# A change to a kernel

A Trainium2 kernel in Tile for eight cores. Each change is traced through the code before it is run; then its result is given, and at the end why.

## The inputs

From the reference program:

~~~python
D_MODEL = 2048
BATCH = 1
SEQ = 512
DEPTH = 1
D_MIX = D_MODEL
CHUNK = 128
SGU_GROUPS = 8
SGU_DIM = (D_MIX // 2) // SGU_GROUPS
SGU_WIDTH = SGU_GROUPS * SGU_DIM
HEAD_DIM = 64
N_Q_HEADS = (D_MIX // 2) // HEAD_DIM
N_KV_HEADS = 2
WINDOW = 128
ATTN_WIDTH = N_Q_HEADS * HEAD_DIM
KV_WIDTH = N_KV_HEADS * HEAD_DIM
IN_WIDTH = 2 * SGU_WIDTH + ATTN_WIDTH + 2 * KV_WIDTH
PEER_HEADS = 8
N_KEYS = 128
N_EXPERTS = N_KEYS * N_KEYS
PEER_TOPK = 16
D_QUERY = 256
EXPERT_BLOCK = 128
EPS = 1e-6
kernel_name = "hybrid_gmlp_swa_sink_peer_block"
_first_inputs = setup_float32
_narrow_inputs = setup_float32
_drawn_inputs = setup_float32
def setup_float32(seed: int = 0) -> dict:
    key = jax.random.key(0)
    ks = jax.random.split(key, 16)
    L = DEPTH
    def nrm(k, shape, scale):
        return jax.random.normal(k, shape, jnp.float32) * scale
    return {
        "x": nrm(ks[0], (BATCH, SEQ, D_MODEL), 1.0),
        "norm1_g": 1.0 + nrm(ks[1], (L, D_MODEL), 0.01),
        "w_in": nrm(ks[2], (L, D_MODEL, IN_WIDTH), D_MODEL ** -0.5),
        "sgu_ln_g": 1.0 + nrm(ks[3], (L, SGU_GROUPS, SGU_DIM), 0.01),
        "sgu_ln_b": nrm(ks[4], (L, SGU_GROUPS, SGU_DIM), 0.01),
        "w_spatial": nrm(ks[5], (L, SGU_GROUPS, CHUNK, CHUNK), CHUNK ** -0.5),
        "b_spatial": 1.0 + nrm(ks[6], (L, SGU_GROUPS, CHUNK), 0.01),
        "attn_sinks": nrm(ks[7], (L, N_Q_HEADS), 0.5),
        "w_out": nrm(ks[8], (L, D_MIX, D_MODEL), D_MIX ** -0.5),
        "norm2_g": 1.0 + nrm(ks[9], (L, D_MODEL), 0.01),
        "w_query": nrm(ks[10], (L, D_MODEL, PEER_HEADS * D_QUERY), D_MODEL ** -0.5),
        "sub_keys": nrm(ks[11], (L, 2, N_KEYS, D_QUERY // 2), (D_QUERY // 2) ** -0.5),
        "expert_down": nrm(ks[12], (L, N_EXPERTS, D_MODEL), D_MODEL ** -0.5),
        "expert_up": nrm(ks[13], (L, N_EXPERTS, D_MODEL), PEER_HEADS ** -0.5),
        "norm_f_g": 1.0 + nrm(ks[14], (D_MODEL,), 0.01),
    }
def setup_float32(seed=0):
    import zlib
    import numpy as np
    out = dict(_first_inputs(seed))
    spreads = {}
    factors = {}
    for name, (base, spread) in spreads.items():
        noise = np.random.default_rng([zlib.crc32(name.encode()), seed]).standard_normal(out[name].shape)
        drawn = base * np.exp(spread * noise) if base else spread * noise
        out[name] = __import__('jax').numpy.asarray(drawn.astype(out[name].dtype))
    for name, factor in factors.items():
        out[name] = (out[name] * factor).astype(out[name].dtype)
    return out
def setup_float32(seed=0):
    out = dict(_narrow_inputs(seed))
    wider = {'norm1_g': 4.32,
     'sgu_ln_g': 7.29,
     'sgu_ln_b': 7.58,
     'b_spatial': 5.83,
     'attn_sinks': 11.51,
     'norm2_g': 3.79,
     'norm_f_g': 6.27}
    for name, times in wider.items():
        mean = out[name].mean()
        out[name] = (mean + times * (out[name] - mean)).astype(out[name].dtype)
    return out
def setup_float32(seed=0):
    import zlib
    import numpy as np
    out = dict(_drawn_inputs(seed))
    spreads = {}
    factors = {}
    for name, (base, spread) in spreads.items():
        noise = np.random.default_rng([zlib.crc32(name.encode()), seed]).standard_normal(out[name].shape)
        drawn = base * np.exp(spread * noise) if base else spread * noise
        out[name] = __import__('jax').numpy.asarray(drawn.astype(out[name].dtype))
    for name, factor in factors.items():
        out[name] = (out[name] * factor).astype(out[name].dtype)
    return out
def setup_inputs():
    return {k: jnp.asarray(v).astype(jnp.bfloat16) for k, v in setup_float32(0).items()}
~~~

## The kernel

This version passes the check below. Parts that the changes do not touch are left out, as marked.

~~~python
from contextlib import ExitStack
import concourse.bass as bass
import concourse.tile as tile
from concourse import mybir
BF = mybir.dt.bfloat16
F32 = mybir.dt.float32
U32 = mybir.dt.uint32
ALU = mybir.AluOpType
ACTF = mybir.ActivationFunctionType
AX = mybir.AxisListType
ALL = ("core_a", "core_b", "hbm")
GROUPS = [list(range(8))]
# ... lines 13 to 29 left out
def kernel(tc, ins, outs):
# ... lines 31 to 35 left out
    wq_d = ins["w_query"][0]
    down_d = ins["expert_down"][0]
    up_d = ins["expert_up"][0]
    pid = nc.sync.partition_id()
    es = ExitStack()
    with es:
# ... lines 42 to 44 left out
        P = es.enter_context(tc.sbuf_pool(name="persist", bufs=1))
        PS = es.enter_context(tc.psum_pool(name="ps", bufs=1))
        def pg(shape=(128, 512), dt=F32, name="pg"):
            return PS.tile(list(shape), dt, name=name, tag="g", bufs=4)
        def pt(shape=(128, 1024), dt=BF, name="pt"):
            return PS.tile(list(shape), dt, name=name, tag="t", bufs=2)
        def pd(shape=(128, 1024), dt=BF, name="pd"):
            return PS.tile(list(shape), dt, name=name, tag="d", bufs=2)
        ident = P.tile([128, 128], BF, name="ident")
        blk1 = P.tile([128, 128], BF, name="blk1")
        half = P.tile([128, 1], F32, name="half")
        dT = [P.tile([128, 16, 128], BF, name=f"dT{i}") for i in range(16)]
        h2T = P.tile([128, 2, 8, 2, 256], BF, name="h2T")
# ... lines 58 to 61 left out
        rbc2 = P.tile([128, 512], BF, name="rbc2")
# ... lines 63 to 65 left out
        A = p1.enter_context(tc.sbuf_pool(name="p1", bufs=1))
# ... lines 67 to 70 left out
        snk = A.tile([128, 2], BF, name="snk")
# ... lines 72 to 75 left out
        wq = A.tile([128, 16, 256], BF, name="wq")
        dns = []
        def load_dn():
# ... lines 79 to 83 left out
            src = down_d[128 * i:128 * (i + 1), :]
            if i in ON_PE:
                nc.sync.dma_start(out=dn, in_=src)
            else:
                for e in range(4):
                    nc.sync.dma_start(out=dn[:, 512 * e:512 * (e + 1)],
# ... lines 90 to 96 stand in the diff
            return i, hf, tp
        def dp_ev(st, eng="a"):
            i, hf, tp = st
            dst = dT[i][:, 8 * hf:8 * hf + 8, :].rearrange("p k e -> p (k e)")
            if eng == "a":
                nc.scalar.copy(dst, tp[:])
            else:
                nc.vector.tensor_copy(dst, tp[:])
        def dpv(i, hf):
            v = dns[i].rearrange("p (e b k) -> p k e b", e=4, k=16)
            nc.vector.transpose(dT[i][:, 8 * hf:8 * hf + 8, :].rearrange("p k (e a) -> p k e a", e=4),
                                v[:, 8 * hf:8 * hf + 8])
        onef = A.tile([128, 128], F32, name="onef")
        oneb = A.tile([128, 128], BF, name="oneb")
# ... lines 111 to 115 left out
        g1T = A.tile([128, 16], F32, name="g1T")
        ss = A.tile([128, 4], F32, name="ss")
        rstd = A.tile([128, 4], F32, name="rstd")
        dg = A.tile([128, 4, 128], BF, name="dg")
        rbc1 = A.tile([128, 512], F32, name="rbc1")
        g2T = A.tile([128, 2], F32, name="g2T")
        wspT = A.tile([128, 128], BF, name="wspT")
        snf = A.tile([128, 2], F32, name="snf")
        vk = A.tile([128, 4, 192], BF, name="vk")
        vg = A.tile([128, 4, 128], BF, name="vg")
        qT = A.tile([128, 512], BF, name="qT")
        ut = A.tile([128, 512], BF, name="ut")
# ... lines 128 to 132 left out
        bst = A.tile([128, 4, 6], F32, name="bst")
        mv = A.tile([128, 4, 2], F32, name="mv")
        rs = A.tile([128, 4], F32, name="rs")
        vn = A.tile([128, 4, 128], BF, name="vn")
        aT = A.tile([128, 512], BF, name="aT")
# ... lines 138 to 144 left out
        dflat = [t[:].rearrange("p k e -> p (k e)") for t in dT]
        xs = [dflat[12 + T] for T in range(4)]
        wi = [dflat[8 + c].rearrange("p (k c) -> p k c", k=4) for c in range(4)]
        junk = dflat[5]
        xT = A0.tile([128, 16, 512], BF, name="xT")
        w_v = w_in.rearrange("(k p) c -> p k c", p=128)
# ... lines 151 to 173 stand in the diff
        nc.gpsimd.affine_select(out=ident[:], in_=ident[:], compare_op=ALU.is_equal, fill=0.0,
                                base=0, pattern=[[-1, 128]], channel_multiplier=1)
        nc.gpsimd.dma_start(out=wsp[:], in_=ins["w_spatial"][0, 0])
        nc.gpsimd.dma_start(out=g2s[:], in_=ins["norm2_g"][:])
        nc.gpsimd.dma_start(out=bsp[:], in_=ins["b_spatial"][0])
        nc.gpsimd.dma_start(out=snk[:], in_=ins["attn_sinks"][:].to_broadcast([128, 2]))
        nc.gpsimd.memset(onef[:], 1.0)
        nc.gpsimd.memset(half[:], -0.5)
        nc.gpsimd.memset(oneb[:], 1.0)
# ... lines 183 to 196 left out
        gfl = ins["norm_f_g"].rearrange("(c n) -> c n", c=8).unsqueeze(1).to_broadcast([8, 16, 256])
        def rsqrt(dst, src, scale):
            nc.gpsimd.tensor_scalar(out=dst, in0=src, scalar1=scale, scalar2=EPS, op0=ALU.mult, op1=ALU.add)
            nc.gpsimd.tensor_tensor(out=dst, in0=dst, in1=half[:, 0:1].to_broadcast([128, dst.shape[-1]]), op=ALU.pow)
        def keep_warm(n, warm=None):
            if warm is None:
                warm = pd((128, 512), F32, name="warm")
            for _ in range(n):
                nc.tensor.matmul(warm[:], zero[:, 0:128], zero[:], start=True, stop=True)
        keep_warm(10)
        smp = pt(name="smp")
        nc.tensor.transpose(smp[:, 0:16], gsm[:], ident[0:16, 0:16])
        nc.vector.tensor_copy(g1T[:], smp[:, 0:16])
# ... lines 210 to 213 left out
        cc = C1.enter_context(tc.collective(replica_groups=GROUPS, sems=8,
                                            shared_outs=[t[:] for t in aTf + bTf + sq8] + [h2T[:]]))
        bT = A0.tile([128, 512], BF, name="bT")
        scr = A0.tile([1, 8], BF, name="scr")
        def after(ap):
            nc.sync.dma_start(out=scr[:], in_=ap)
        def xpose(T):
            for hf in range(2):
                tp = pt() if hf == 0 else pd()
                for k in range(8):
                    kk = hf * 8 + k
                    nc.tensor.transpose(tp[:, 128 * k:128 * (k + 1)], xs[T][:, 128 * kk:128 * (kk + 1)], ident[:])
                dst = xT[:, hf * 8:hf * 8 + 8, 128 * T:128 * (T + 1)]
                src = tp[:].rearrange("p (k t) -> p k t", k=8)
                if hf == 0:
                    nc.vector.tensor_copy(dst, src)
                else:
# ... lines 231 to 321 stand in the diff
                nc.vector.bn_aggr(out=mv[:, T, :], in_=bst[:, T, :])
            rsqrt(rs[:, 2 * p:2 * p + 2], mv[:, 2 * p:2 * p + 2, 1], 1.0)
        def ln_apply(p):
            for T in (2 * p, 2 * p + 1):
                nc.gpsimd.tensor_scalar(out=vn[:, T, :], in0=vg[:, T, :], scalar1=mv[:, T, 0:1], scalar2=rs[:, T:T + 1],
                                        op0=ALU.subtract, op1=ALU.mult)
        def keys(p):
            cs = slice(256 * p, 256 * p + 256)
            tk = pt((128, 256), name="tk")
            for b in range(2):
                nc.tensor.transpose(tk[:, 128 * b:128 * (b + 1)], vk[:, 2 * p + b, 64:192], ident[:])
            nc.vector.tensor_copy(kz[0][0:64, cs], tk[0:64, :])
            nc.vector.tensor_copy(kz[1][64:128, cs], tk[64:128, :])
# ... lines 335 to 341 stand in the diff
                    T = 2 * p + b
                    lo = 128 if T == 0 else 0
                    nc.tensor.matmul(sc[:, b, lo:256], qT[:, 128 * T:128 * (T + 1)],
                                     kz[h][:, 128 * T - 128 + lo:128 * T + 128], start=False, stop=(b == 1))
        def maxes(p):
            for h in range(2):
# ... lines 348 to 361 stand in the diff
        def exps(p):
            for h in range(2):
                for b in range(2):
                    T = 2 * p + b
                    nc.scalar.activation(out=pb[p][:, h, b, :], in_=scs[p, h][:, b, :], func=ACTF.Exp,
                                         scale=rstd8[:, T:T + 1], bias=nmx[:, p, h, b:b + 1],
                                         accum_out=den[:, p, h, b:b + 1])
                if h == 0:
                    nc.scalar.activation(out=esk[:, p], in_=esk[:, p], func=ACTF.Exp)
        sps = {}
        def gated_mix(p):
            sp = sps[p] = pt((128, 256), F32, name="sp")
            for b in range(2):
                nc.tensor.matmul(sp[:, 128 * b:128 * (b + 1)], vn[:, 2 * p + b, :], wspT[:], start=(b == 0), stop=(b == 1))
        def gated_out(p):
            cs = slice(256 * p, 256 * p + 256)
            nc.vector.scalar_tensor_tensor(out=at[:, cs].rearrange("p (b t) -> p b t", b=2),
                                           in0=sps[p][:].rearrange("p (b t) -> p b t", b=2), scalar=gT[:],
                                           in1=Cb[:].unsqueeze(1).to_broadcast([128, 2, 128]), op0=ALU.mult, op1=ALU.add)
        def gated_mul(p):
            cs = slice(256 * p, 256 * p + 256)
            nc.vector.tensor_tensor(out=aT[:, cs], in0=at[:, cs], in1=uT[:, cs], op=ALU.mult)
        def gated_send(p):
            ia = cc.remote_dma_broadcast_einops(aTf[p][:], aT[:, 256 * p:256 * p + 256], remote_sem=cc.sems[p],
                                                repeat="R p x -> S p R x")
            cc.wait_inc(cc.sems[p], ia, acquire=[aTf[p][:]])
        tpps, pTs, obs = {}, {}, {}
        def norm_add(p, h):
            nc.vector.tensor_tensor(out=den[:, p, h], in0=den[:, p, h], in1=esk[:, p, h], op=ALU.add)
        def norm_rec(p, h):
            nc.vector.reciprocal(den[:, p, h], den[:, p, h])
        def att_norm(p, h):
            if h == 0:
                tpps[p] = pt((128, 2, 2, 2, 128), name="tpp")
            for b in range(2):
                nc.vector.tensor_scalar(out=pb[p][:, h, b, :], in0=pb[p][:, h, b, :], scalar1=den[:, p, h, b:b + 1],
                                        scalar2=None, op0=ALU.mult)
                for s in range(2):
# ... lines 400 to 406 stand in the diff
        def att_out(p, h):
            if h == 0:
                obs[p] = pt((128, 256), F32, name="ob")
            for b in range(2):
                T = 2 * p + b
                ss_ = [1] if T == 0 else [0, 1]
                for s in ss_:
                    nc.tensor.matmul(obs[p][64 * h:64 * h + 64, 128 * b:128 * (b + 1)], vk[:, T - 1 + s, 0:64],
                                     pTs[p, h][:, b, s, :], start=(s == ss_[0]), stop=(s == 1))
        def att_send(p):
            cs = slice(256 * p, 256 * (p + 1))
# ... lines 418 to 429 stand in the diff
        nc.tensor.transpose(smq[:, 4:5], lng[0:1, 0, :], ident[0:1, 0:1])
# ... lines 431 to 488 stand in the diff
            for d in range(2):
                for b in range(2):
                    nc.tensor.matmul(xps[p][d][:, 128 * b:128 * (b + 1)], xo[:, 2 * p + b, d:256:2], ident[:],
                                     start=(b == 0), stop=False)
        def x_part(p, z, d, last=False):
            for k in range(8):
                nc.tensor.matmul(xps[p][d][:], wo[:, 8 * z + k, d:256:2], (aTf, bTf)[z][p][:, k, :],
                                 start=False, stop=(last and k == 7))
        def x_evac(p):
            cs = slice(256 * p, 256 * (p + 1))
            nc.vector.tensor_scalar(out=h2l[p][:, 0, :], in0=xps[p][0][:], scalar1=g2T[:, 0:1], scalar2=None, op0=ALU.mult)
            nc.scalar.activation(out=h2l[p][:, 1, :], in_=xps[p][1][:], func=ACTF.Copy, scale=g2T[:, 1:2])
            ih = cc.remote_dma_broadcast_einops(h2T[:, p].rearrange("p c d x -> p (c d x)"),
                                                h2l[p][:].rearrange("p d x -> p (d x)"),
                                                remote_sem=cc.sems[4 + p], repeat="R (i c) x -> S (R i) (c x)",
                                                sizes=dict(i=16, c=8))
            cc.wait_inc(cc.sems[4 + p], ih, acquire=[h2T[:, p]])
            for d in range(2):
                nc.scalar.activation(out=x2q[p][:, d, :], in_=xps[p][d][:], func=ACTF.Square)
            for d in range(2):
                nc.scalar.copy(xr[:, d, cs], xps[p][d][:])
        def x_sq(p):
            ssp = pt((1, 256), F32, name="ssp")
            for d in range(2):
                nc.tensor.matmul(ssp[:], oneb[:, 0:1], x2q[p][:, d, :], start=(d == 0), stop=(d == 1))
            nc.vector.tensor_copy(ssr[p][:], ssp[:])
            isq = cc.remote_dma_broadcast_einops(sq8[p][:], ssr[p][:], remote_sem=cc.sems[6 + p], repeat="R p x -> S (R p) x")
            cc.wait_inc(cc.sems[6 + p], isq, acquire=[sq8[p][:]])
        def x_trans(T):
            xtp = pt((128, 256), name="xtp")
            for d in range(2):
                nc.tensor.transpose(xtp[:, 128 * d:128 * (d + 1)], xr[:, d, 128 * T:128 * (T + 1)], ident[:])
            nc.scalar.copy(xt[:, T, :].rearrange("p (m d) -> p d m", d=2), xtp[:].rearrange("p (d m) -> p d m", d=2))
        qps = []
        def q_part(p, k0, k1):
            if k0 == 0:
                qps.append(pg((128, 2, 256), name="qp"))
            for kk in range(k0, k1):
                for s in range(2):
                    nc.tensor.matmul(qps[p][:, s, :], wq[:, kk, 128 * s:128 * (s + 1)], h2T[:, p, kk // 2, kk % 2, :],
                                     start=(kk == 0 and s == 0), stop=(kk == 15 and s == 1))
# ... lines 530 to 533 left out
        def r2_col(p):
            r2p = pt((128, 2), F32, name="r2p")
            for b in range(2):
                nc.tensor.matmul(r2p[:, b:b + 1], sq8[p][:, 128 * b:128 * (b + 1)], oneb[0:8, 0:1], start=True, stop=True)
            nc.scalar.activation(out=r2c[p][:], in_=r2p[:], func=ACTF.Sqrt, scale=1.0 / 2048, bias=epsa[:])
            nc.vector.reciprocal(r2c[p][:], r2c[p][:])
            for b in range(2):
                nc.vector.tensor_scalar(out=dg2[p][:, b, :], in0=ident[:], scalar1=r2c[p][:, b:b + 1], scalar2=None, op0=ALU.mult)
        def r2_row(p):
            rb2 = pt((128, 256), F32, name="rb2")
            nc.tensor.matmul(rb2[:], oneb[:], dg2[p][:].rearrange("p a b -> p (a b)"), start=True, stop=True)
            nc.scalar.copy(rbc2[:, 256 * p:256 * p + 256], rb2[:])
        def q_evac(p):
            cs = slice(256 * p, 256 * p + 256)
            nc.vector.tensor_tensor(out=qTr[:, :, cs], in0=qps[p][:], in1=rbc2[:, cs].unsqueeze(1).to_broadcast([128, 2, 256]),
                                    op=ALU.mult)
        def h2_scale(p, c0=0, c1=8):
# ... lines 551 to 631 stand in the diff
        p0.close()
        p1.close()
        B = es.enter_context(tc.sbuf_pool(name="p2", bufs=1))
        gat = B.tile([128, 4, 16, 128], BF, name="gat")
        io_j = B.tile([128, 128], F32, name="io_j")
        iota = B.tile([128, 128, 8], BF, name="iota")
        nc.gpsimd.iota(io_j[:], pattern=[[1, 128]], base=0, channel_multiplier=0, allow_small_or_imprecise_dtypes=True)
        nc.gpsimd.tensor_copy(iota[:], io_j[:].unsqueeze(2).to_broadcast([128, 128, 8]))
# ... lines 640 to 651 left out
        def route_p(*qs):
            for q in qs:
                ptr = pt((128, 3, 16), name="ptr")
# ... lines 655 to 657 left out
                nc.scalar.copy(IJW[:], ptr[:])
        def route_o(q, tb):
# ... lines 660 to 663 left out
            def bc(c):
                return IJW[:, c, 8 * tb:8 * tb + 8].unsqueeze(1).to_broadcast([128, 128, 8])
            nc.vector.tensor_tensor(out=oA[:], in0=iota[:], in1=bc(0), op=ALU.is_equal)
            nc.vector.tensor_tensor(out=oB[:], in0=iota[:], in1=bc(1), op=ALU.is_equal)
            nc.vector.tensor_tensor(out=oA[:], in0=oA[:], in1=bc(2), op=ALU.mult)
        def route_g(q, tb):
# ... lines 670 to 673 left out
            for t4 in range(2):
                gp = pt((128, 512), F32, name="gp")
# ... lines 676 to 679 left out
                nc.scalar.copy(Gs[:, :, :, t0:t0 + 4].rearrange("p s i t -> p t (s i)"),
# ... lines 681 to 688 left out
        def route_s(*qs):
            for q in qs:
                rsp = pt((128, 256), F32, name="rsp")
                for s in range(2):
                    nc.tensor.matmul(rsp[:, 128 * s:128 * (s + 1)], qTr[:, s, 128 * q:128 * (q + 1)], skT[:, s, :],
                                     start=True, stop=True)
                nc.scalar.copy(ssb[:, q, :], rsp[:])
        def down_tile(i, dp, mid={}):
            for kk in range(16):
# ... lines 698 to 703 stand in the diff
            ixf = B.tile([128, 2, 16], BF, name="ixf", tag="ixf", bufs=2)
            for s in range(2):
                sv = ssb[:, q, 128 * s:128 * (s + 1)]
                wk = B.tile([128, 128], F32, name="wk", tag="wk", bufs=2)
# ... lines 708 to 721 left out
            nc.vector.tensor_tensor(out=cd[:], in0=v[:, 0, :].unsqueeze(2).to_broadcast([128, 16, 16]),
                                    in1=v[:, 1, :].unsqueeze(1).to_broadcast([128, 16, 16]), op=ALU.add)
# ... lines 724 to 738 left out
            nc.vector.tensor_scalar(out=nm[:], in0=tv[:, 0:1], scalar1=-1.0, scalar2=None, op0=ALU.mult)
            yield
            nc.scalar.activation(out=tv[:], in_=tv[:], func=ACTF.Exp, bias=nm[:], accum_out=zs[:])
# ... lines 742 to 752 left out
            for s in range(2):
                oh = B.tile([128, 16, 16], BF, name="oh", tag="oh", bufs=4)
                ohs_.append(oh)
                nc.vector.tensor_tensor(out=oh[:], in0=abf[:, s, :].unsqueeze(2).to_broadcast([128, 16, 16]),
                                        in1=io16.unsqueeze(1).to_broadcast([128, 16, 16]), op=ALU.is_equal)
                nc.gpsimd.tensor_tensor(out=oh[:], in0=oh[:], in1=ixf[:, s, :].unsqueeze(1).to_broadcast([128, 16, 16]),
                                        op=ALU.mult)
# ... lines 760 to 768 left out
            nc.vector.tensor_scalar(out=pk[:, 2, :], in0=tv[:], scalar1=zs[:], scalar2=None, op0=ALU.mult)
# ... lines 770 to 777 left out
        def expand(i):
            while len(dns) < min(16, i + 3):
                load_dn()
            dpv(i, 0)
            dpv(i, 1)
            load_up()
        up = [B.tile([128, 2048], BF, name=f"up{i}") for i in range(8)]
        up = [u[:] for u in up] + [dT[i][:].rearrange("p k e -> p (k e)") for i in range(8)]
# ... lines 786 to 791 left out
            nc.sync.dma_start(out=up[i], in_=up_d[128 * i:128 * (i + 1), :])
        def gate(q, i0, i1):
            gv = gat[:, q, i0:i1].rearrange("p i (r t) -> p i r t", r=8)
            nc.vector.tensor_tensor(out=gv, in0=gv, in1=Gr[q][:, :, i0:i1].rearrange("p r i t -> p i r t"), op=ALU.mult)
# ... lines 796 to 813 stand in the diff
        ev = [(topk, 0, 1, {10: (5,), 24: (6, 7)}), (expand, 8),
              (topk, 2, 3, {4: (9,), 9: (10,), 14: (11,), 20: (12,), 25: (13,)})]
        for e in ev:
            if e[0] is expand:
# ... lines 818 to 828 left out
        for i in range(2, 16):
            dp = pg(name="dpm")
# ... lines 831 to 837 left out
            down_tile(i, dp, {11: {8: lambda: route_p(0, 1)}, 13: {8: lambda: route_g(0, 0)}, 14: {8: lambda: route_g(0, 1)}, 15: {8: lambda: route_p(2, 3)}}.get(i, {}))
            nc.scalar.activation(out=gat[:, :, i, :], in_=dp[:].rearrange("p (q t) -> p q t", q=4), func=ACTF.Gelu)
# ... lines 840 to 849 left out
        def gemm_up(q, banks, ns, i0, i1):
            for i in range(i0, i1):
                for n in ns:
                    nc.tensor.matmul(banks[n][:], gat[:, q, i, :], up[i][:, 512 * n:512 * (n + 1)],
# ... lines 854 to 919 left out
~~~

## The check

Each version is built for the chip and then run in the instruction-level simulator with its race detector on. The run must end, and the outputs must be finite and agree with the reference within bounds. A version can fail by a data race, a semaphore race, a deadlock, NaN or inf, wrong values, a read of memory that it has not written, or a refusal by the build. The simulator fills memory that was never written with NaN and refuses most reads of bytes that still belong to an earlier tile. Tile gives a tile its slot at its first write; tiles of one tag take their slots in the order in which the code first writes them, while other ready work may be reordered; a deadlock over slots is found when the kernel is built.

## Change 1, to the kernel above

~~~diff
--- before.py
+++ after.py
@@ -90,7 +90,7 @@
                                       in_=src[32 * e:32 * (e + 1)].rearrange("a (g c) -> g a c", g=4))
             dns.append(dn)
         def dp_pe(i, hf):
-            tp = pd(name="dp")
+            tp = pt(name="dp")
             v = dns[i].rearrange("e (p k) -> e k p", k=16)
             for k in range(8):
                 nc.tensor.transpose(tp[:, 128 * k:128 * (k + 1)], v[:, 8 * hf + k], ident[:])
@@ -151,23 +151,39 @@
         nc.scalar.dma_start(out=gsm[:], in_=ins["norm1_g"][0].rearrange("(k p) -> k p", p=128))
         def load_x(T):
             nc.sync.dma_start(out=xs[T], in_=x[128 * T:128 * (T + 1), :])
+        def load_w(c, part):
+            ks = slice(4 * c, 4 * c + 4)
+            for o, n, src in (((256, 128, pid * 128 + 2048), (384, 64, (pid // 4) * 64 + 3072), (448, 64, (pid // 4) * 64 + 3200)),
+                              ((0, 128, pid * 128), (128, 128, pid * 128 + 1024)))[part]:
+                nc.sync.dma_start(out=wi[c][:, :, o:o + n], in_=w_v[:, ks, bass.ds(src, n)])
         load_x(0)
         load_x(1)
-        for c in range(4):
-            if c == 3:
-                load_x(2)
-            ks = slice(4 * c, 4 * c + 4)
-            for o, n, src in ((128, 128, pid * 128 + 1024), (256, 128, pid * 128 + 2048), (0, 128, pid * 128),
-                              (384, 64, (pid // 4) * 64 + 3072), (448, 64, (pid // 4) * 64 + 3200)):
-                nc.sync.dma_start(out=wi[c][:, :, o:o + n], in_=w_v[:, ks, bass.ds(src, n)])
+        load_w(0, 0)
+        load_w(1, 0)
+        load_x(2)
         load_x(3)
+        load_w(0, 1)
+        load_w(2, 0)
+        load_w(3, 0)
+        for c in (1, 2, 3):
+            load_w(c, 1)
         nc.sync.dma_start(out=lng[:, 0, :], in_=ins["sgu_ln_g"][0].to_broadcast([128, 128]))
         nc.sync.dma_start(out=lng[:, 1, :], in_=ins["sgu_ln_b"][0].to_broadcast([128, 128]))
         nc.sync.dma_start(out=sk[:], in_=ins["sub_keys"][0].rearrange("s k d -> k s d"))
         nc.sync.dma_start(out=wo[:], in_=w_out.rearrange("(k p) n -> p k n", p=128))
         nc.sync.dma_start(out=xo[:], in_=x[:, bass.ds(pid * 256, 256)].rearrange("(t p) n -> p t n", p=128))
         load_dn()
-        load_dn()
+        nc.sync.dma_start(out=wq[:], in_=wq_d.rearrange("(p k) c -> p k c", k=16))
+        def load_more():
+            after(bT[0:1, 256:264])
+            load_dn()
+            after(aT[0:1, 256:264])
+            load_dn()
+            after(h2l[0][0:1, 1, 0:8])
+            load_dn()
+            after(h2l[1][0:1, 1, 0:8])
+            for _ in range(4):
+                load_dn()
         zero = A.tile([128, 512], BF, name="zero")
         nc.vector.memset(zero[:], 0.0)
         nc.gpsimd.memset(ident[:], 1.0)
@@ -231,91 +247,90 @@
                     nc.scalar.copy(dst, src)
         def sumsq(T, c0=0):
             nc.scalar.activation(out=junk[:, c0:], in_=xs[T][:, c0:], func=ACTF.Square, accum_out=ss[:, T:T + 1])
-        def gain(c, k0=0, k1=4):
-            for k in range(k0, k1):
+        def gain(c, part, eng=nc.vector):
+            for k in range(4):
+                w = wi[c][:, k, 0:256] if part else wi[c][:, k, 256:512]
+                eng.tensor_scalar(out=w, in0=w, scalar1=g1T[:, 4 * c + k:4 * c + k + 1], scalar2=1.0, op0=ALU.mult, op1=ALU.mult)
+        za = [pg((128, 2, 256), name=f"za{p}") for p in range(2)]
+        zb = [pg((128, 2, 256), name=f"zb{p}") for p in range(2)]
+        def proj(c, p, part):
+            cs = slice(256 * p, 256 * p + 256)
+            acc = (za, zb)[part][p]
+            for k in range(4):
+                kk = 4 * c + k
                 w = wi[c][:, k, :]
-                nc.vector.tensor_scalar(out=w, in0=w, scalar1=g1T[:, 4 * c + k:4 * c + k + 1], scalar2=None, op0=ALU.mult)
-        qu, zn = [], []
-        for p in range(2):
-            qu.append(pg((128, 2, 256), name=f"qu{p}"))
-            zn.append(pg((128, 2, 256), name=f"zn{p}"))
-        def proj(c, p, k0=0, k1=4):
-            cs = slice(256 * p, 256 * p + 256)
-            for k in range(k0, k1):
-                kk = 4 * c + k
-                wk_ = wi[c][:, k, :]
-                wvk = wk_.rearrange("p (m z c) -> p m z c", m=2, z=2)
+                nc.tensor.matmul(acc[:, 0, :], w[:, 0:128] if part else w[:, 256:384], xT[:, kk, cs],
+                                 start=(kk == 0), stop=False)
                 for b in range(2):
                     T = 2 * p + b
-                    nc.tensor.matmul(zn[p][:, b, :], xT[:, kk, 128 * T:128 * (T + 1)], wvk[:, :, 1, :],
-                                     start=(kk == 0 and b == 0), stop=(kk == 15 and b == 1))
-                nc.tensor.matmul(qu[p][:, 0, :], wk_[:, 256:384], xT[:, kk, cs], start=(kk == 0), stop=False)
-                nc.tensor.matmul(qu[p][:, 1, :], wk_[:, 0:128], xT[:, kk, cs], start=False, stop=(kk == 15))
+                    nc.tensor.matmul(acc[:, 1, 128 * b:128 * b + 128], xT[:, kk, 128 * T:128 * (T + 1)],
+                                     w[:, 128:256] if part else w[:, 384:512], start=False, stop=(kk == 15 and b == 1))
         def rstds(p):
             h = slice(2 * p, 2 * p + 2)
             rsqrt(rstd[:, h], ss[:, h], 1.0 / 2048)
             nc.gpsimd.tensor_scalar(out=rstd8[:, h], in0=rstd[:, h], scalar1=0.125, scalar2=0.0, op0=ALU.mult, op1=ALU.add)
             nc.gpsimd.tensor_scalar(out=nrstd8[:, h], in0=rstd[:, h], scalar1=-0.125, scalar2=0.0, op0=ALU.mult, op1=ALU.add)
-        def rstd_row(p):
-            for T in (2 * p, 2 * p + 1):
+        def rstd_row():
+            for T in range(4):
                 nc.vector.tensor_scalar(out=dg[:, T, :], in0=ident[:], scalar1=rstd[:, T:T + 1], scalar2=None, op0=ALU.mult)
-            rbp = pt((128, 256), F32, name="rbp")
-            nc.tensor.matmul(rbp[:], oneb[:], dg[:, 2 * p:2 * p + 2, :].rearrange("p a b -> p (a b)"), start=True, stop=True)
-            nc.scalar.copy(rbc1[:, 256 * p:256 * p + 256], rbp[:])
+            rbp = pt((128, 512), F32, name="rbp")
+            nc.tensor.matmul(rbp[:], oneb[:], dg[:].rearrange("p a b -> p (a b)"), start=True, stop=True)
+            nc.scalar.copy(rbc1[:], rbp[:])
         dum = A.tile([128, 1], F32, name="dum")
-        def gelu_table():
-            nc.scalar.activation(out=dum[:], in_=half[:], func=ACTF.Gelu)
         xpose(0)
         xpose(1)
         sumsq(0)
         sumsq(1)
         rstds(0)
-        gain(0)
-        proj(0, 0)
-        gain(1)
-        proj(1, 0)
-        rstd_row(0)
-        gelu_table()
-        gain(2)
-        proj(2, 0)
+        gain(0, 0)
+        proj(0, 0, 0)
+        gain(1, 0)
+        proj(1, 0, 0)
         xpose(2)
+        xpose(3)
+        gain(0, 1, nc.gpsimd)
         sumsq(2)
-        gain(3)
-        proj(3, 0, 0, 2)
-        xpose(3)
-        proj(3, 0, 2, 4)
+        sumsq(3)
+        nc.scalar.activation(out=dum[:], in_=half[:], func=ACTF.Exp)
+        rstds(1)
+        gain(1, 1, nc.gpsimd)
+        proj(0, 1, 0)
+        proj(1, 1, 0)
+        gain(2, 0)
+        proj(2, 0, 0)
+        proj(2, 1, 0)
+        gain(3, 0)
+        proj(3, 0, 0)
+        proj(3, 1, 0)
         def params():
             nc.vector.tensor_copy(g2T[:], smq[:, 0:4:2])
             nc.vector.tensor_copy(gT[:], smq[:, 4:5])
             nc.vector.tensor_copy(wspT[:], smq[:, 128:256])
             nc.vector.tensor_copy(skT[:].rearrange("p a b -> p (a b)"), smq[:, 256:512])
-            nc.vector.tensor_scalar(out=snf[:], in0=snk[:], scalar1=-1.0, scalar2=None, op0=ALU.mult)
-        def z_keys(p, bs=(0, 1)):
-            for T in [2 * p + b for b in bs]:
+        def z_keys(p):
+            for b in range(2):
+                T = 2 * p + b
                 nc.vector.tensor_scalar(out=vk[:, T, 64:192].rearrange("p (r c) -> p r c", r=2),
-                                        in0=zn[p][:, T % 2, 128:192].unsqueeze(1).to_broadcast([128, 2, 64]),
+                                        in0=za[p][:, 1, 128 * b:128 * b + 64].unsqueeze(1).to_broadcast([128, 2, 64]),
                                         scalar1=rstd[:, T:T + 1], scalar2=None, op0=ALU.mult)
         def z_query(p):
             cs = slice(256 * p, 256 * p + 256)
-            if p == 0:
-                nc.vector.tensor_copy(qT[:, cs], qu[p][:, 0, :])
-            else:
-                nc.scalar.copy(qT[:, cs], qu[p][:, 0, :])
+            nc.scalar.copy(qT[:, cs], za[p][:, 0, :])
+        def z_values(p):
+            for b in range(2):
+                T = 2 * p + b
+                nc.scalar.activation(out=vk[:, T, 0:64], in_=za[p][:, 1, 128 * b + 64:128 * b + 128], func=ACTF.Copy,
+                                     scale=rstd[:, T:T + 1])
         def z_ut(p):
             cs = slice(256 * p, 256 * p + 256)
-            nc.vector.tensor_tensor(out=ut[:, cs], in0=qu[p][:, 1, :], in1=rbc1[:, cs], op=ALU.mult)
+            nc.vector.tensor_tensor(out=ut[:, cs], in0=zb[p][:, 0, :], in1=rbc1[:, cs], op=ALU.mult)
         def z_gelu(p):
-            for T in (2 * p, 2 * p + 1):
-                nc.scalar.activation(out=vg[:, T, :], in_=zn[p][:, T % 2, 0:128], func=ACTF.Gelu, scale=rstd[:, T:T + 1])
-            if p == 0:
-                z_values(p)
-                z_ut(p)
             cs = slice(256 * p, 256 * p + 256)
+            for b in range(2):
+                T = 2 * p + b
+                nc.scalar.activation(out=vg[:, T, :], in_=zb[p][:, 1, 128 * b:128 * b + 128], func=ACTF.Gelu,
+                                     scale=rstd[:, T:T + 1])
             nc.scalar.activation(out=uT[:, cs], in_=ut[:, cs], func=ACTF.Gelu)
-        def z_values(p):
-            for T in (2 * p, 2 * p + 1):
-                nc.scalar.activation(out=vk[:, T, 0:64], in_=zn[p][:, T % 2, 192:256], func=ACTF.Copy,
-                                     scale=rstd[:, T:T + 1])
         def ln_stats(p):
             for T in (2 * p, 2 * p + 1):
                 nc.vector.bn_stats(out=bst[:, T, :], in_=vg[:, T, :])
@@ -335,7 +350,7 @@
         scs = {}
         def scores(p):
             for h in range(2):
-                sc = scs[p, h] = pd((128, 2, 256), F32, name="sc")
+                sc = scs[p, h] = (pg if p else pd)((128, 2, 256), F32, name="sc")
                 mk = mask[:] if p == 0 else mask[:, 1, :].unsqueeze(1).to_broadcast([128, 2, 256])
                 nc.tensor.matmul(sc[:], ident[:], mk, start=True, stop=False)
                 for b in range(2):
@@ -348,14 +363,8 @@
                 nc.vector.tensor_reduce(out=mx[:, p, h, :], in_=scs[p, h][:], axis=AX.X, op=ALU.max)
             for b in range(2):
                 T = 2 * p + b
-                if p == 1:
-                    nc.vector.bn_stats(out=bst[:, T, :], in_=vg[:, T, :])
                 nc.vector.scalar_tensor_tensor(out=nmx[:, p, :, b], in0=mx[:, p, :, b], scalar=nrstd8[:, T:T + 1],
                                                in1=snf[:], op0=ALU.mult, op1=ALU.min)
-            if p == 1:
-                for T in (2, 3):
-                    nc.vector.bn_aggr(out=mv[:, T, :], in_=bst[:, T, :])
-                rsqrt(rs[:, 2:4], mv[:, 2:4, 1], 1.0)
             nc.vector.tensor_tensor(out=esk[:, p], in0=nmx[:, p], in1=snf[:].unsqueeze(2).to_broadcast([128, 2, 2]),
                                     op=ALU.subtract)
         pb = [A.tile([128, 2, 2, 256], BF, name=f"pb{p}") for p in range(2)]
@@ -400,7 +409,7 @@
                     nc.tensor.transpose(tpps[p][:, h, b, s, :], pb[p][:, h, b, 128 * s:128 * (s + 1)], ident[:])
         def att_evac(p, h):
             pT = pTs[p, h] = A.tile([128, 2, 2, 128], BF, name="pT", tag="pT", bufs=4)
-            if p == h == 1:
+            if h == 1:
                 nc.scalar.copy(pT[:], tpps[p][:, h])
             else:
                 nc.vector.tensor_copy(pT[:], tpps[p][:, h])
@@ -418,12 +427,49 @@
             nc.vector.tensor_copy(bT[:, cs], obs[p][:])
             ib = cc.remote_dma_broadcast_einops(bTf[p][:], bT[:, cs], remote_sem=cc.sems[2 + p], repeat="R p x -> S p R x")
             cc.wait_inc(cc.sems[2 + p], ib, acquire=[bTf[p][:]])
+        z_query(0)
         z_keys(0)
-        z_query(0)
-        z_gelu(0)
-        proj(0, 1, 0, 1)
+        z_values(0)
         keys(0)
-        proj(0, 1, 1, 2)
+        nc.vector.tensor_scalar(out=snf[:], in0=snk[:], scalar1=-1.0, scalar2=None, op0=ALU.mult)
+        z_query(1)
+        z_keys(1)
+        z_values(1)
+        proj(0, 0, 1)
+        scores(0)
+        rstd_row()
+        keys(1)
+        maxes(0)
+        exps(0)
+        proj(1, 0, 1)
+        scores(1)
+        gain(2, 1)
+        gain(3, 1)
+        maxes(1)
+        exps(1)
+        proj(2, 0, 1)
+        for h in range(2):
+            norm_add(0, h)
+        for h in range(2):
+            norm_rec(0, h)
+        proj(3, 0, 1)
+        att_norm(0, 0)
+        att_norm(0, 1)
+        proj(0, 1, 1)
+        att_evac(0, 0)
+        att_evac(0, 1)
+        z_ut(0)
+        proj(1, 1, 1)
+        att_out(0, 0)
+        att_out(0, 1)
+        att_send(0)
+        for h in range(2):
+            norm_add(1, h)
+        for h in range(2):
+            norm_rec(1, h)
+        proj(2, 1, 1)
+        att_norm(1, 0)
+        att_norm(1, 1)
         smq = pt(name="smq")
         for d in range(2):
             nc.tensor.transpose(smq[:, 2 * d:2 * d + 1], g2s[:].rearrange("o (p d) -> o d p", d=2)[:, d], ident[0:1, 0:1])
@@ -431,58 +477,30 @@
         nc.tensor.transpose(smq[:, 128:256], wsp[:], ident[:])
         nc.tensor.transpose(smq[:, 256:384], sk[:, 0, :], ident[:])
         nc.tensor.transpose(smq[:, 384:512], sk[:, 1, :], ident[:])
-        scores(0)
+        proj(3, 1, 1)
+        z_gelu(0)
+        att_evac(1, 0)
+        att_evac(1, 1)
+        att_out(1, 0)
+        att_out(1, 1)
+        att_send(1)
+        z_ut(1)
+        z_gelu(1)
         ln_stats(0)
+        ln_apply(0)
         params()
-        proj(0, 1, 2, 4)
         cps = pt((128, 128), F32, name="cps")
         nc.tensor.matmul(cps[:], lng[:, 1, :], wspT[:], start=True, stop=False)
         nc.tensor.matmul(cps[:], oneb[0:1, :], bsp[:], start=False, stop=True)
-        ln_apply(0)
-        maxes(0)
         nc.vector.tensor_copy(Cb[:], cps[:])
-        exps(0)
-        sumsq(3)
-        rstds(1)
-        gelu_table()
-        proj(1, 1)
-        gated_mix(0)
-        gated_out(0)
-        norm_add(0, 0)
-        gated_mul(0)
-        gated_send(0)
-        norm_rec(0, 0)
-        proj(2, 1, 0, 2)
-        att_norm(0, 0)
-        norm_add(0, 1)
-        norm_rec(0, 1)
-        proj(2, 1, 2, 3)
-        att_norm(0, 1)
-        att_evac(0, 0)
-        att_evac(0, 1)
-        proj(2, 1, 3, 4)
-        proj(3, 1, 0, 1)
-        att_out(0, 0)
-        att_out(0, 1)
-        att_send(0)
-        proj(3, 1, 1, 3)
-        rstd_row(1)
-        proj(3, 1, 3, 4)
-        z_keys(1)
-        z_query(1)
-        z_ut(1)
-        z_gelu(1)
-        z_values(1)
-        after(bT[0:1, 0:8])
-        nc.sync.dma_start(out=wq[:], in_=wq_d.rearrange("(p k) c -> p k c", k=16))
-        load_dn()
-        load_dn()
+        ln_stats(1)
+        ln_apply(1)
         h2l = [A0.tile([128, 2, 256], BF, name=f"h2l{p}") for p in range(2)]
         x2q = [A0.tile([128, 2, 256], BF, name=f"x2q{p}") for p in range(2)]
         ssr = [A0.tile([1, 256], BF, name=f"ssr{p}") for p in range(2)]
         xps = []
         def x_start(p, warm=0):
-            xps.append([pg((128, 256), name="xp") for _ in range(2)])
+            xps.append([(pg if p else pd)((128, 256), F32, name="xp") for _ in range(2)])
             for _ in range(warm):
                 for d in range(2):
                     nc.tensor.matmul(xps[p][d][:], zero[:, 0:128], zero[:, 0:256], start=True, stop=True)
@@ -551,81 +569,55 @@
             for c in range(c0, c1):
                 nc.vector.tensor_tensor(out=h2T[:, p, c], in0=h2T[:, p, c], op=ALU.mult,
                                         in1=rbc2[:, 256 * p:256 * p + 256].unsqueeze(1).to_broadcast([128, 2, 256]))
-        def down_half(dp, i, p):
-            for kk in range(16):
-                nc.tensor.matmul(dp[:, 256 * p:256 * p + 256], dT[i][:, kk, :], h2T[:, p, kk // 2, kk % 2, :],
-                                 start=(kk == 0), stop=(kk == 15))
         x_start(0)
-        keys(1)
-        x_part(0, 0, 0)
-        scores(1)
-        maxes(1)
-        ln_apply(1)
-        exps(1)
-        x_part(0, 0, 1)
+        x_part(0, 1, 0)
+        x_part(0, 1, 1)
+        gated_mix(0)
+        gated_out(0)
+        gated_mul(0)
+        gated_send(0)
+        d00 = dp_pe(0, 0)
+        dp_ev(d00)
         x_start(1)
-        x_part(0, 1, 0, True)
+        x_part(1, 1, 0)
         gated_mix(1)
-        norm_add(1, 0)
-        norm_rec(1, 0)
-        att_norm(1, 0)
-        x_part(0, 1, 1, True)
-        x_evac(0)
-        norm_add(1, 1)
-        norm_rec(1, 1)
-        att_norm(1, 1)
         gated_out(1)
         gated_mul(1)
         gated_send(1)
-        d00 = dp_pe(0, 0)
-        att_evac(1, 0)
-        att_evac(1, 1)
-        att_out(1, 0)
-        att_out(1, 1)
-        att_send(1)
+        x_part(0, 0, 0, True)
+        x_part(0, 0, 1, True)
+        x_evac(0)
+        x_part(1, 1, 1)
+        d01 = dp_pe(0, 1)
+        dp_ev(d01)
         x_sq(0)
-        d01 = dp_pe(0, 1)
-        dp_ev(d00)
-        dp_ev(d01)
         nc.vector.tensor_scalar(out=io_p[:], in0=io_p[:], scalar1=15, scalar2=None, op0=ALU.bitwise_and)
         nc.vector.tensor_copy(io_f[:], io_p[:])
         nc.vector.tensor_scalar(out=blk1[:], in0=io_f[:], scalar1=0.0, scalar2=None, op0=ALU.is_equal)
+        x_part(1, 0, 0, True)
+        x_part(1, 0, 1, True)
+        x_evac(1)
+        load_more()
+        d10 = dp_pe(1, 0)
+        x_sq(1)
+        dp_ev(d10)
         dpv(2, 0)
-        x_part(1, 0, 0)
-        x_part(1, 0, 1)
-        d10 = dp_pe(1, 0)
         d11 = dp_pe(1, 1)
-        q_part(0, 0, 6)
         r2_col(0)
-        dp_ev(d10)
         dp_ev(d11)
+        q_part(0, 0, 8)
+        r2_row(0)
         dpv(2, 1)
-        x_part(1, 1, 0, True)
-        x_part(1, 1, 1, True)
-        x_evac(1)
-        after(h2l[1][0:1, 1, 0:8])
-        load_dn()
-        load_dn()
-        load_dn()
-        r2_row(0)
-        q_part(0, 6, 16)
-        x_sq(1)
+        q_part(0, 8, 16)
+        q_evac(0)
+        r2_col(1)
         h2_scale(0)
-        q_evac(0)
+        q_part(1, 0, 8)
+        r2_row(1)
         dpv(3, 0)
-        dp0 = pg(name="dpm")
-        dp1 = pg(name="dpm")
-        down_half(dp0, 0, 0)
-        down_half(dp1, 1, 0)
-        q_part(1, 0, 8)
-        r2_col(1)
-        q_part(1, 8, 13)
-        r2_row(1)
-        q_part(1, 13, 16)
+        q_part(1, 8, 16)
+        q_evac(1)
         dpv(3, 1)
-        q_evac(1)
-        for _ in range(2):
-            load_dn()
         C1.close()
         order.close()
         nc.gpsimd.dma_start(out=gf[:], in_=gfl)
@@ -698,6 +690,11 @@
                 if kk in mid:
                     mid[kk]()
                 nc.tensor.matmul(dp[:], dT[i][:, kk, :], h2T[:, :, kk // 2, kk % 2, :], start=(kk == 0), stop=(kk == 15))
+        dp0 = pg(name="dpm")
+        down_tile(0, dp0, {4: lambda: route_s(0, 1), 12: lambda: route_s(2, 3)})
+        h2_scale(1)
+        nc.vector.tensor_tensor(out=dp0[:, 256:512], in0=dp0[:, 256:512], in1=rbc2[:, 256:512], op=ALU.mult)
+        nc.scalar.activation(out=gat[:, :, 0, :], in_=dp0[:].rearrange("p (q t) -> p q t", q=4), func=ACTF.Gelu)
         def topk(q):
             v = B.tile([128, 2, 16], F32, name="v", tag="v", bufs=2)
             ix = B.tile([128, 2, 16], U32, name="ix", tag="ix", bufs=2)
@@ -796,18 +793,9 @@
         def x_pair(a, b):
             x_trans(a)
             x_trans(b)
-        down_half(dp0, 0, 1)
-        h2_scale(1)
-        nc.vector.tensor_tensor(out=dp0[:, 256:512], in0=dp0[:, 256:512], in1=rbc2[:, 256:512], op=ALU.mult)
-        route_s(0, 1)
-        nc.scalar.activation(out=gat[:, :, 0, :], in_=dp0[:].rearrange("p (q t) -> p q t", q=4), func=ACTF.Gelu)
-        down_half(dp1, 1, 1)
-        nc.scalar.activation(out=gat[:, :, 1, :], in_=dp1[:].rearrange("p (q t) -> p q t", q=4), func=ACTF.Gelu)
-        x_pair(0, 1)
-        x_pair(2, 3)
-        route_s(2, 3)
-        dpv(4, 0)
-        dpv(4, 1)
+        dp = pg(name="dpm")
+        down_tile(1, dp, {4: lambda: x_pair(0, 1), 12: lambda: x_pair(2, 3)})
+        nc.scalar.activation(out=gat[:, :, 1, :], in_=dp[:].rearrange("p (q t) -> p q t", q=4), func=ACTF.Gelu)
         ix2 = cc.remote_dma_broadcast_einops(x2[:].rearrange("p q n -> p (q n)"), xt[:].rearrange("p q n -> p (q n)"),
                                              remote_sem=cc.sems[8], rearrange="R (S i) x -> S (R i) x", sizes=dict(i=16))
         cc.wait_inc(cc.sems[8], ix2, acquire=[x2[:]])
~~~

### Trace

1. Hunks in order.
- `dp_pe`: tile moves from tag "d" (2 slots) to tag "t" (2 slots).
- Loads: `load_w(c, part)` splits the `wi` loads; `wq` loads early; one `load_dn()` stays here, and `load_more()` holds seven, spaced by `after(...)` on `bT`, `aT`, `h2l`.
- Projection: `qu`/`zn` become `za`/`zb` (tag "g"); `gain` takes a part and an engine; `rstd_row` covers four blocks.
- `scores(1)` uses tag "g"; `maxes` loses its `bn_stats`/`bn_aggr`; `att_evac` sends h=1 to ScalarE.
- The attention order is rewritten; `x_start(0)` uses tag "d".
- The x, q and down order is rewritten; `down_half` goes.
- `down_tile(0, dp0, ...)` and `down_tile(1, dp, ...)` replace the halves; `route_s` and `x_pair` become `mid` calls; the `dpv(4, ...)` pair goes.

2. Are the `wi` columns still matched? `load_w` part 0 fills 256:512 (q 128, key 64, value 64); part 1 fills 0:256 (u, v). `gain(c, 0)` scales 256:512 and `gain(c, 1)` scales 0:256. `proj` part 0 reads 256:384 and 384:512; part 1 reads 0:128 and 128:256. `z_keys` reads `za[p][:, 1, 128b:128b+64]`, the key columns; `z_values` reads the next 64. `zb[p][:, 0]` is u and `[:, 1]` is v. Every `proj(c, p, part)` follows its `gain`. The sixteen combinations appear once each: part 0 as (0,0),(1,0),(0,1),(1,1),(2,0),(2,1),(3,0),(3,1), and part 1 with p=0 and then p=1. Columns and counts agree.

3. Does one bank hold two groups safely? In `acc`, the kk=0 matmul on `acc[:, 0, :]` has `start=True`; the Trainium skill's PSUM page says this clears the written-bits of the whole 2 KiB bank on the quadrants touched. The kk=0 writes to `acc[:, 1, ...]` have `start=False`, find clear bits and overwrite. Later trips add, and kk=15 closes. All 128 partitions are written, so the sums hold.

4. Could tag "g" (4 slots) lock? First writes run `za0, za1, zb0, sc(1,0), sc(1,1), zb1, xp, xp, qp0, qp1, dp0, dp`. `sc(1,0)` takes the fourth slot. `sc(1,1)` needs a `za` freed, and the readers `z_query`, `z_keys` and `z_values` of both p stand earlier. `zb1` takes the other `za`. The `x_start(1)` tiles need two of `zb0, sc, sc, zb1`; their readers (`maxes(1)`, `exps(1)`, `z_ut`, `z_gelu`) precede it. `qp0` and `qp1` take the remaining two, and `dp0` and `dp` follow `x_evac(1)`. No cycle appears.

5. Tag "d": `warm`, four `xpose` tiles, `sc(0,0)`, `sc(0,1)`, then both `xps[0]`. The scores end at `exps(0)`, long before `x_start(0)`. Clear.

6. Tag "t": `smp`, `xpose` tiles, `tk0, rbp, tk1, tpp0, ob0, tpp1, smq, ob1, cps, sp0, dp, sp1, dp, ssp, dp, ssp, dp, r2p...`. `smq` lives until `params()`. `ob1` therefore needs the `tpp1` slot, and `att_evac(1, 0)` and `att_evac(1, 1)` precede `att_out(1, 0)`. `cps` takes a slot freed by `att_send(1)` or `params()`, both earlier. `d10` and the second `ssp` sit together; the `ssp` copy and `dp_ev(d10)` precede `d11`. No cycle here either.

7. Are moved reads written first? `snf` is written before `maxes(0)`. `rstds(1)` comes before `rstd_row()`, which precedes `z_ut`. `ln_stats(1)` and its `rsqrt` replace the block taken from `maxes`, before `gated_mix(1)`. `params()` writes `wspT` and `gT` ahead of `cps` and `gated_out`. `load_more()` runs after `x_evac(1)`, so `bT`, `aT` and both `h2l` exist and are written. The GpSimd `gain` and its neighbours touch SBUF only. These hold.

8. Is `h2T` scaled once per use? `q_part(0, ...)` ends before `h2_scale(0)`. `down_tile(0, dp0)` reads half 0 scaled and half 1 raw; `h2_scale(1)` follows, and `dp0[:, 256:512]` is multiplied by `rbc2[:, 256:512]`. `down_tile(1, dp)` reads both halves scaled. The arithmetic matches.

9. Are enough `dns` loaded? One, plus 1+1+1+4, gives `dns[0..7]`. Uses before `topk` are 0 and 1 (`dp_pe`) and 2 and 3 (`dpv`). `expand(5)` asks for `len(dns) >= 8`. Enough. The slot count of `dn` is in lines left out and is not judged.

10. Who fills each `dT[i]`? `dp_ev` fills `dT[0]` and `dT[1]`. `dpv(2, 0)`, `dpv(2, 1)`, `dpv(3, 0)` and `dpv(3, 1)` fill 2 and 3. The removed lines `dpv(4, 0)` and `dpv(4, 1)` filled 4, and no added line carries them. `ev` is unchanged: `{10: (5,), 24: (6, 7)}`, `(expand, 8)`, then 9 to 13. Index 4 is in none of them. Tiles 14 and 15 must be filled in lines left out; those lines are unchanged, and the passing version filled 4 by the removed pair.

11. Who reads `dT[4]`? `for i in range(2, 16)` calls `down_tile(i, dp, ...)`. At i=2 it reads `dT[2]` and at i=3 `dT[3]`, both written. At i=4, kk=0, the stationary operand is `dT[4][:, 0, :]`. The printed aliases of `dT` are 12 to 15 (`xs`), 8 to 11 (`wi`) and 5 (`junk`). Index 4 has an alias only in `up`, as `up[12]`, an expert-up load needed after the down product. `dns[4]` is loaded and never transposed. So `dT[4]` has no printed writer ahead of its read, and its bytes are unwritten: NaN fill, or a refused read.

12. Could something unseen change that? An unprinted alias could leave finite stale bytes there and give wrong values. An unprinted `expand(4)` would have repeated the removed pair in the passing code, which is unlikely.

13. Weighing: PSUM rings, projection columns, scaling and load order all closed. The lost transpose of block 4 is met on every schedule, first at `down_tile(4, ...)`. The forecast is a read of memory never written, with wrong values as the runner-up.

Verdict before the run: it reads memory that it has not written, or goes out of bounds (chance of passing: 8 in 100).

### Result

The version read memory that it had not written, or went out of bounds.

~~~text
concourse.bass_interp.WorkerFailure: Worker process crashed during simulation: 1 (exit code 1), 2 (exit code 1), 3 (exit code 1), 4 (exit code 1), 5 (exit code 1), 6 (exit code 1), 7 (exit code 1), 8 (exit code 1)
Worker 1 raised RuntimeError: Attempt to read data for sbuf tensor dT4_113 (id: 13) accessed memory that's uninitialized
(The other workers' errors are in this exception's `raised`, and on stderr.)
~~~

## Trying a fix

Steps 10 and 11 found it: `dT4` in the message is `dT[4]`, whose writers `dpv(4, 0)` and `dpv(4, 1)` change 1 removed. The repair must restore both before `down_tile(4, ...)`; after tile 1's Gelu keeps the new order intact.

~~~diff
--- before.py
+++ after.py
@@ -797,4 +797,6 @@
         down_tile(1, dp, {4: lambda: x_pair(0, 1), 12: lambda: x_pair(2, 3)})
         nc.scalar.activation(out=gat[:, :, 1, :], in_=dp[:].rearrange("p (q t) -> p q t", q=4), func=ACTF.Gelu)
+        dpv(4, 0)
+        dpv(4, 1)
         ix2 = cc.remote_dma_broadcast_einops(x2[:].rearrange("p q n -> p (q n)"), xt[:].rearrange("p q n -> p (q n)"),
                                              remote_sem=cc.sems[8], rearrange="R (S i) x -> S (R i) x", sizes=dict(i=16))
~~~

The two transposes write all sixteen k-blocks of `dT[4]` before its first product. `load_more()` has already loaded `dns[4]`, so no tile or load is added. `dns[4]` now stays live until these reads, but they precede the `expand` calls that load further tiles. The remaining risk is a second fault in the reordered collective or attention part, which the early read could have hidden; the traced PSUM and data order makes a pass more likely. Chance of passing: 77 in 100.

The patched version passed the check.

The pass confirms that a writer for block 4 was what the check lacked. The patch cures the fault: `dT[4]` is filled before its read, and of the change only the removal of the pair is taken back. By the printed code the pair could also stand after `dpv(3, 1)`, where `dns[4]` is already loaded. The collective and attention reordering ran only as a whole, so no single hunk is proven, and the patched version was not run on a chip.

## Why change 1 failed

The rule that decides the case, that unwritten memory may as a rule not be read, comes from the stated check. Before the change, the deleted pair filled block 4 ahead of the loop `for i in range(2, 16)`: the first call k 0 to 7, the second k 8 to 15.

On a chip (not run) the matmul would multiply by whatever SBUF held, so column i=4 of `gat` would be wrong: that follows from the code.

The trace in hindsight. The forecast was right. Step 10 decided it by finding index 4 in no printed writer, and step 11 followed it to the read at i=4.

Steps 9, 10 and 12 rested partly on left-out lines: the `dn` slot count, the writers of 14 and 15, and a possible unseen alias or `expand(4)`. The result settles the last for the failing version, since the bytes were uninitialized. The patched version, which differs only by the added pair, passes, so the rings of steps 4 to 6 build, the `dn` slots suffice and 14 and 15 are written.

To carry over. When a change reorders a schedule and deletes calls that each fill one indexed tile, list every index the consuming loop reads and find a remaining writer for each before its trip.
